# A change to a kernel

A Trainium2 kernel in raw Bass. Each change is traced through the code before it is run; then its result is given, and at the end why.

## The inputs

From the reference program:

~~~python
D_MODEL = 1024
BATCH = 1
SEQ = 512
DEPTH = 2
DEC_BATCH = 8
DEC_SEQ = 4
PAST_LEN = 2048
PAGE_SIZE = 128
N_META = 16
N_ATTN = (DEPTH + 1) // 2
N_SSM = DEPTH // 2
WINDOW = 128
BLOCK = WINDOW
HEAD_DIM = 128
ATTN_WIDTH = 2 * D_MODEL
N_HEADS = ATTN_WIDTH // HEAD_DIM
N_KV_HEADS = 4
GQA_GROUP = N_HEADS // N_KV_HEADS
ATTN_PROJ = ATTN_WIDTH + 2 * N_KV_HEADS * HEAD_DIM + ATTN_WIDTH
D_INNER = 2 * D_MODEL
SSM_HEAD_DIM = 64
SSM_HEADS = D_INNER // SSM_HEAD_DIM
D_STATE = 128
SSM_GROUPS = 4
CONV_W = 4
CONV_DIM = D_INNER + 2 * SSM_GROUPS * D_STATE
SSM_PROJ = D_INNER + CONV_DIM + SSM_HEADS
SSM_CHUNK = 128
EPS = 1e-6
kernel_name = "swa_sink_mamba2_interleaved_step"
_drawn_inputs = setup_inputs
def setup_inputs(seed: int = 0) -> dict:
    key = jax.random.key(seed)
    ks = jax.random.split(key, 24)
    f32 = jnp.float32
    w_buf = min(WINDOW, PAST_LEN)
    nrm = lambda k, shape, s=1.0: jax.random.normal(k, shape, f32) * s
    dt0 = jnp.exp(jax.random.uniform(ks[15], (N_SSM, SSM_HEADS), f32) * (math.log(0.1) - math.log(0.001)) + math.log(0.001))
    return {
        "x_prompt": nrm(ks[0], (BATCH, SEQ, D_MODEL)),
        "x_sample": nrm(ks[1], (DEC_BATCH, DEC_SEQ, D_MODEL)),
        "cache_k": nrm(ks[2], (N_ATTN, DEC_BATCH, w_buf, N_KV_HEADS, HEAD_DIM)),
        "cache_v": nrm(ks[3], (N_ATTN, DEC_BATCH, w_buf, N_KV_HEADS, HEAD_DIM)),
        "state_conv": nrm(ks[4], (N_SSM, DEC_BATCH, CONV_W - 1, CONV_DIM)),
        "state_ssm": nrm(ks[5], (N_SSM, DEC_BATCH, SSM_HEADS, SSM_HEAD_DIM, D_STATE), 0.1),
        "meta_tokens": nrm(ks[6], (N_META, D_MODEL)),
        "norm_w": 1.0 + nrm(ks[7], (DEPTH, D_MODEL), 0.02),
        "w_attn_in": nrm(ks[8], (N_ATTN, D_MODEL, ATTN_PROJ), D_MODEL ** -0.5),
        "q_norm_w": 1.0 + nrm(ks[9], (N_ATTN, HEAD_DIM), 0.02),
        "k_norm_w": 1.0 + nrm(ks[10], (N_ATTN, HEAD_DIM), 0.02),
        "attn_sinks": nrm(ks[11], (N_ATTN, N_HEADS), 0.5),
        "w_attn_out": nrm(ks[12], (N_ATTN, ATTN_WIDTH, D_MODEL), ATTN_WIDTH ** -0.5),
        "w_ssm_in": nrm(ks[13], (N_SSM, D_MODEL, SSM_PROJ), D_MODEL ** -0.5),
        "conv_w": nrm(ks[14], (N_SSM, CONV_W, CONV_DIM), CONV_W ** -0.5),
        "conv_b": nrm(ks[16], (N_SSM, CONV_DIM), 0.01),
        "dt_bias": dt0 + jnp.log(-jnp.expm1(-dt0)),
        "a_log": jnp.log(jax.random.uniform(ks[17], (N_SSM, SSM_HEADS), f32, 1.0, 16.0)),
        "d_skip": 1.0 + nrm(ks[18], (N_SSM, SSM_HEADS), 0.02),
        "ssm_norm_w": 1.0 + nrm(ks[19], (N_SSM, D_INNER), 0.02),
        "w_ssm_out": nrm(ks[20], (N_SSM, D_INNER, D_MODEL), D_INNER ** -0.5),
    }
def setup_inputs(seed=0):
    import zlib
    import numpy as np
    out = dict(_drawn_inputs(seed))
    spreads = {}
    factors = {'q_norm_w': 8.0,
     'attn_sinks': 64.0,
     'conv_b': 3.328,
     'd_skip': 15.302,
     'ssm_norm_w': 12.419}
    for name, (base, spread) in spreads.items():
        noise = np.random.default_rng([zlib.crc32(name.encode()), seed]).standard_normal(out[name].shape)
        drawn = base * np.exp(spread * noise) if base else spread * noise
        out[name] = __import__('jax').numpy.asarray(drawn.astype(out[name].dtype))
    for name, factor in factors.items():
        out[name] = (out[name] * factor).astype(out[name].dtype)
    return out
~~~

## The kernel

This version passes the check below. Parts that the changes do not touch are left out, as marked.

~~~python
from contextlib import ExitStack
import numpy as np
import concourse.bass as bass
from concourse import mybir
F32 = mybir.dt.float32
F32R = mybir.dt.float32r
ACT = mybir.ActivationFunctionType
ALU = mybir.AluOpType
P = 128
D_MODEL, SEQ, N_META, DEC_B, DEC_S = 1024, 512, 16, 8, 4
PROMPT = N_META + SEQ
SAMPLE = DEC_B * DEC_S
T = PROMPT + SAMPLE
HALF = T // 2
GROUPS = 4
HEADS = 4
WIDTH = HEADS * P
# ... lines 18 to 24 left out
UNITS = len(ORDER)
STAGES = 2 * GROUPS
HALO = 3
SEG = HALO + DEC_S
CONV_IN = HALO + PROMPT + DEC_B * SEG
# ... lines 30 to 39 left out
C_ID, C_MASK, C_CAUS, C_SMASK, C_LAST, C_BTOK, C_BEND, C_RESET, C_SATT = np.cumsum(
# ... lines 41 to 66 left out
def plan():
    slabs, halves = [], []
    def add(kind, stage, count, tiles_per_slab, first=0):
# ... lines 70 to 90 left out
def build(nc, x_prompt, x_sample, cache_k, cache_v, state_conv, state_ssm, meta_tokens, norm_w,
# ... lines 92 to 95 left out
    slab_no = {key: n for n, key in enumerate(slabs)}
# ... lines 97 to 135 left out
    with ctx:
# ... lines 137 to 195 left out
        xc = at("xc", [P, HEADS, T])
# ... lines 197 to 210 left out
        sT = [at(f"sT{i}", [P, WIDTH]) for i in range(2)]
# ... lines 212 to 216 left out
        last = at("last", [P, 3, P], offset=where["sT0"])
# ... lines 218 to 227 left out
        conv_tok = at("conv_tok", [24, 768], offset=where["xw"])
# ... lines 229 to 238 left out
        pS = ctx.enter_context(nc.psum_tensor("pS", [P, 2, 512], F32))
        pT_ = ctx.enter_context(nc.psum_tensor("pT_", [P, 2, 512], F32))
        pO = ctx.enter_context(nc.psum_tensor("pO", [P, 2, 512], F32))
        flat = lambda t: t[:, :, :].rearrange("p a b -> p (a b)")
        fS, fT, fO = flat(pS), flat(pT_), flat(pO)
        misc = pO[:, 1, :]
        def sem(name):
            return ctx.enter_context(nc.semaphore(name))
# ... lines 247 to 256 left out
        sqx_ready, ssx_done, rs_ready = sem("sqx_ready"), sem("ssx_done"), sem("rs_ready")
# ... lines 258 to 261 left out
        s_done, soft_a, exp_done, p_ready = sem("s_done"), sem("soft_a"), sem("exp_done"), sem("p_ready")
        t_done, pt_ready, pv_done, o_ready = sem("t_done"), sem("pt_ready"), sem("pv_done"), sem("o_ready")
        silu_ready, og_ready, og_hi, og_lo = sem("silu_ready"), sem("og_ready"), sem("og_hi"), sem("og_lo")
        dve_step, act_step = sem("dve_step"), sem("act_step")
# ... lines 266 to 269 left out
        ci_in, hal_tr, conv_done, act_ready = sem("ci_in"), sem("hal_tr"), sem("conv_done"), sem("act_ready")
# ... lines 271 to 273 left out
        ec_ready, yoff_read = sem("ec_ready"), sem("yoff_read")
# ... lines 275 to 278 left out
        seg_done, l_done, m_done = sem("seg_done"), sem("l_done"), sem("m_done")
        a_done, xw_done, b_done = sem("a_done"), sem("xw_done"), sem("b_done")
        st_done, d_done = sem("st_done"), sem("d_done")
        sn_in = [sem(f"sn_in{i}") for i in range(STATE_SLOTS)]
# ... lines 283 to 288 stand in the diff
        yt_done, yout_ready = sem("yt_done"), sem("yout_ready")
        y_out = [sem(f"y_out{i}") for i in range(2)]
        ident = cst[:, C_ID:C_ID + P]
        conv_wc = lambda tap, tile: par[:, tap * 24 + tile:tap * 24 + tile + 1]
# ... lines 293 to 315 left out
        def part_of(part):
            return slice(EARLY, T) if part else slice(0, EARLY)
        block = ctx.enter_context(nc.Block())
        @block.sync
        def _(sp):
# ... lines 321 to 324 left out
            def load_slabs(upto):
                while issued[0] < upto:
                    n = issued[0]
                    if n >= RAW_SLOTS:
                        sp.wait_ge(w_hi, n - RAW_SLOTS + 1)
                        sp.wait_ge(w_lo, n - RAW_SLOTS + 1)
                    dst = slab_view(raw[n % RAW_SLOTS], slabs[n][0])
                    for c0, w, src in slab_source(n):
                        sp.dma_start(dst[:, :, c0:c0 + w], src).then_inc(w_raw[n % RAW_SLOTS], 16)
                    issued[0] += 1
            load_slabs(2)
# ... lines 336 to 356 left out
            for s in range(GROUPS):
                load_slabs(slab_no[("gate", s, 1)] + 1)
# ... lines 359 to 368 left out
                load_slabs(slab_no[("gate", s, 1)] + 2)
# ... lines 370 to 377 left out
            load_slabs(slab_no[("x", GROUPS, 0)] + 1)
# ... lines 379 to 382 left out
            for g in range(GROUPS):
# ... lines 384 to 386 left out
                else:
                    sp.wait_ge(rs_ready, 2)
                for c0, w, d0 in ((g * WIDTH, WIDTH, 0), (2048 + g * P, P, WIDTH), (2560 + g * P, P, WIDTH + P)):
                    sp.dma_start(conv_tok[:, d0:d0 + w], sc[:, c0:c0 + w]).then_inc(ci_in, 16)
# ... lines 391 to 393 left out
                    u = DEC_B * g + b
                    if u >= STATE_SLOTS:
                        sp.wait_ge(sn_out[u % STATE_SLOTS], 16 * (u // STATE_SLOTS))
                    sp.dma_start(s_in[u % STATE_SLOTS][:, :, :], rows(state_ssm, b)).then_inc(sn_in[u % STATE_SLOTS], 16)
# ... lines 398 to 403 stand in the diff
                    load_slabs(slab_no[("x", s, 1)] + 1)
                    sp.wait_ge(a_ready, 1)
                    sp.dma_start(a_scratch, aT[:, :]).then_inc(a_out, 16)
                load_slabs(slab_no[("z", s, 1)] + 1)
# ... lines 408 to 412 left out
                load_slabs(slab_no[("z", s, 1)] + 2)
# ... lines 414 to 419 left out
                load_slabs(min(slab_no[("z", s, 1)] + 4, len(slabs)))
            sp.wait_ge(fs_ready, GROUPS)
            sp.dma_start(final_dst(GROUPS - 1), sT[0][:, :].rearrange("p (t n) -> p t n", t=HEADS)).then_inc(fs_out, 16)
# ... lines 423 to 438 left out
        def _(pool):
# ... lines 440 to 443 left out
            def split_lo(upto):
                while done[0] < upto:
# ... lines 446 to 450 left out
                    for c in range(0, m, LO_PIECE):
                        piece = slice(c, c + LO_PIECE)
                        ins = pool.tensor_tensor(w_lo_buf[n % LO_SLOTS][:, piece], raw[n % RAW_SLOTS][:, piece],
# ... lines 454 to 456 left out
            def decay_state(g, u):
                if u >= 2:
                    pool.wait_ge(b_done, UNITS * g + u + 1)
                    pool.wait_ge(st_done, 5 * g + u - 1)
                    k = ORDER[u] - 1
# ... lines 462 to 467 stand in the diff
                if k > 1:
                    pool.wait_ge(sx_ready, k - 1)
                first = sqx[0] if k == 1 else xsum
                pool.tensor_tensor(xsum[:, :], first[:, :], sqx[k % 2][:, :], ALU.add).then_inc(sx_ready, 1)
                if k == 5:
                    split_lo(slab_no[("dt", GROUPS, 0)] + 1)
            for g in range(GROUPS):
                s = GROUPS + g
                split_lo(slab_no[("z", s, 1)] + 1)
                for u, c in enumerate(ORDER):
                    n = LEN[c]
                    if u == (2 if g + 1 < GROUPS else 5):
                        split_lo(slab_no[("z", s, 1)] + 2)
# ... lines 481 to 484 left out
                        a_j = tok2[0:n, 1, c, SSM_H * g:SSM_H * (g + 1)].unsqueeze(2).to_broadcast([n, SSM_H, n])
                        pool.tensor_tensor(e, e, a_j, ALU.subtract).then_inc(seg_done, 1)
                    decay_state(g, u - 1)
# ... lines 488 to 493 stand in the diff
            done = [0]
            steps = [0]
            def link(ins):
                steps[0] += 1
                ins.then_inc(act_step, 1)
                act.wait_ge(act_step, steps[0])
            def split_hi(count=1):
                for _ in range(count):
# ... lines 502 to 506 left out
                    act.activation(w_hi_buf[n % HI_SLOTS][:, 0:m], raw[n % RAW_SLOTS][:, 0:m],
                                   ACT.Copy).then_inc(w_hi, 1)
# ... lines 509 to 511 left out
            act.dma_start(ident, consts[:, C_ID:C_ID + P]).then_inc(s_ident, 16)
# ... lines 513 to 529 left out
            def norm_scale(layer):
                act.wait_ge(ssx_done, layer + 1)
                v = rs[:, :].rearrange("p (h t) -> p h t", h=2)
                sums = pO[:, :, 0:HALF] if layer else fO[:, X_AT:X_AT + T].rearrange("p (h t) -> p h t", h=2)
                link(act.activation(v, sums, ACT.Ln, bias=eps[:, 0:1], scale=1.0 / D_MODEL))
                act.activation(v, v, ACT.Exp, scale=-0.5).then_inc(rs_ready, 1)
            act.wait_ge(par_tr, 1)
            act.activation(par[:, 0:122], misc[:, 0:122], ACT.Copy).then_inc(par_ready, 1)
            act.activation(par[:, 122:154], misc[:, 128:160], ACT.Copy).then_inc(par_ready, 1)
# ... lines 539 to 548 left out
            for k in range(KM):
                act.wait_ge(x_tr, k + 1)
                src = fS if k % 2 == 0 else fT
                act.activation(x[:, k, :], src[:, X_AT:X_AT + T], ACT.Copy).then_inc(x_ready, 1)
# ... lines 553 to 564 left out
            def exps(s, u):
                c, v = ORDER[u], UNITS * s + u
                n, cc = LEN[c], colsum(c)
                act.wait_ge(soft_a, v + 1)
# ... lines 569 to 580 left out
            def copy_pT(s, u):
# ... lines 582 to 585 left out
                if c == 5:
                    act.activation(pT[:, 0:1024], fT[:, :], ACT.Copy)
                    act.activation(pT[0:32, 1024:1152], misc[0:32, 64:192], ACT.Copy).then_inc(pt_ready, 1)
                elif c == 0:
                    act.activation(pT[0:16, 0:64], fT[0:16, 0:64], ACT.Copy).then_inc(pt_ready, 1)
                elif c == 1:
                    act.activation(pT[0:16, 0:512], fT[0:16, 0:512], ACT.Copy)
                    act.activation(pT[:, 512:1024], fT[:, 512:1024], ACT.Copy).then_inc(pt_ready, 1)
                else:
                    act.activation(pT[:, 0:1024], fT[:, :], ACT.Copy).then_inc(pt_ready, 1)
            def copy_o(s, u):
# ... lines 597 to 601 left out
                act.activation(o[:, :, COL[c]:COL[c] + n],
                               pO[:, 0, 0:4 * n].rearrange("p (h n) -> p h n", h=HEADS),
                               ACT.Copy).then_inc(o_ready, 1)
            for s in range(GROUPS):
# ... lines 606 to 627 left out
                act.activation(tok[0:32, 7, :], fT[0:32, 896:1024], ACT.Copy).then_inc(tok_ready, 1)
# ... lines 629 to 653 left out
                for h in range(HEADS):
                    act.wait_ge(og_ready, 4 * s + h + 1)
                    act.activation(og_hi1[:, h, :], gate[:, h, :], ACT.Copy).then_inc(og_hi, 1)
# ... lines 657 to 659 left out
            act.activation(aneg[:, :], aexp[:, :], ACT.Copy, scale=-1.0).then_inc(neg_a, 1)
# ... lines 661 to 669 left out
            link(act.activation(t2[:, :], t1[:, :], ACT.Abs))
            act.activation(t2[:, :], t2[:, :], ACT.Exp, scale=-1.0).then_inc(dt_e, 1)
            act.wait_ge(dt_u, 1)
            link(act.activation(t4[:, :], t3[:, :], ACT.Ln))
            act.activation(aT[:, :], t4[:, :], ACT.Exp, scale=-1.0).then_inc(dt_ln, 1)
            split_hi()
            def silu_conv(g, i):
# ... lines 677 to 680 left out
                dst = bc[:, i, :] if i < 2 else xc[:, i - 2, :]
                b = conv_bc(conv_tile(g, i))
                act.activation(dst[:, 0:PROMPT], cv[k % 2][:, 0:PROMPT], ACT.Silu, bias=b)
                act.activation(dst[:, PROMPT:T].rearrange("p (b s) -> p b s", b=DEC_B),
                               cv[k % 2][:, PROMPT + HALO:CONV_IN].rearrange("p (b s) -> p b s", s=SEG)[:, :, 0:DEC_S],
                               ACT.Silu, bias=b).then_inc(act_ready, 1)
            def skip(g):
# ... lines 688 to 692 left out
                for t in range(HEADS):
                    act.activation(y[:, t, :], xc[:, t, :], ACT.Copy,
# ... lines 695 to 706 left out
            def load_ec(g, u):
# ... lines 708 to 710 left out
                elif g:
                    act.wait_ge(d_done, 5 * (g - 1) + u + 2)
                src = a_scratch[SSM_H * g:SSM_H * (g + 1), COL[c]:COL[c] + P].rearrange("(t e) n -> e t n", e=2)
# ... lines 714 to 719 stand in the diff
                    act.activation(y_hi[:, t, part_of(part)], z[:, t, part_of(part)], ACT.Copy).then_inc(og_hi, 1)
            for g in range(GROUPS):
                s = GROUPS + g
                silu_conv(g, 0)
                if g:
                    high_y(g - 1, 0)
                    split_hi()
                silu_conv(g, 1)
# ... lines 728 to 733 stand in the diff
                silu_conv(g, 3)
                split_hi(1 if g else 2)
                silu_conv(g, 4)
# ... lines 737 to 742 left out
                act.activation(conv_new[:, :], fT[0:27, 0:768], ACT.Copy).then_inc(cn_new, 1)
                exp_tables()
                if g == 0:
                    act.wait_ge(last_ready, 1)
                    act.activation(ealast[:, :, :].rearrange("p c h -> p (c h)"),
                                   last[:, 0:2, :].rearrange("p a b -> p (a b)")[:, 0:160], ACT.Exp)
                    act.activation(dec_s[:, :, :].rearrange("p t b -> p (t b)"), last[:, 2, :], ACT.Exp)
                    act.activation(ea_s[:, :, :].rearrange("p t b -> p (t b)"), pO[:, 0, :], ACT.Exp)
# ... lines 751 to 765 left out
                for b in range(DEC_B):
                    ins = act.activation(bmask[:, b, :], b_parts[:, :].bitcast(F32), ACT.Copy,
                                         scale=cst[0:STACK, C_BTOK + b:C_BTOK + b + 1])
                ins.then_inc(bmask_ready, 1)
                for b in range(DEC_B):
# ... lines 771 to 781 left out
                    act.activation(sT[b % 2][:, :], pO[:, b % 2, :], ACT.Copy).then_inc(sT_ready, 1)
# ... lines 783 to 795 left out
                def square_y(part):
                    for t in range(HEADS):
                        act.wait_ge(yz_ready, 8 * g + 4 * part + t + 1)
                        act.activation(xc[:, t, part_of(part)], z[:, t, part_of(part)], ACT.Square).then_inc(sqy_ready, 1)
                def scale_y(part):
                    act.wait_ge(ssy_done, 2 * g + part + 1)
                    v = rg[:, part_of(part)]
                    n = T - EARLY if part else EARLY
                    link(act.activation(v, pS[:, part, 0:n], ACT.Ln, bias=eps[:, 0:1], scale=1.0 / WIDTH))
                    act.activation(v, v, ACT.Exp, scale=-0.5).then_inc(rg_ready, 1)
# ... lines 806 to 809 left out
                if g + 1 < GROUPS:
                    split_hi()
                else:
                    high_y(g, 0)
# ... lines 814 to 821 stand in the diff
                if t >= 2:
                    act.wait_ge(y_out[t % 2], 32 * (t // 2))
                src = fS if t % 2 == 0 else fT
                act.activation(yout[t % 2][:, 0:4, :].rearrange("p c d -> p (c d)"), src[:, 0:512], ACT.Copy)
                act.activation(yout[t % 2][0:32, 4, :], src[0:32, 512:640], ACT.Copy).then_inc(yout_ready, 1)
        @block.tensor
        def _(pe):
            def project(kind, s, tile, half):
                j = half_no[(kind, s, tile, half)]
                per = per_slab[kind]
                n = slab_no[(kind, s, tile // per)]
                if tile % per == 0 and half == 0:
                    pe.wait_ge(w_hi, n + 1)
                    pe.wait_ge(w_lo, n + 1)
                if j >= 2:
                    pe.wait_ge(p_evac, j - 1)
                hi = slab_view(w_hi_buf[n % HI_SLOTS], kind)
                lo = slab_view(w_lo_buf[n % LO_SLOTS], kind)
                cols = slice((tile % per) * P, (tile % per + 1) * P)
                tk = slice(half * HALF, (half + 1) * HALF)
                if kind == "out":
                    depth = HEADS
                    a_hi, a_lo = (og_hi1, og_lo1) if s < GROUPS else (y_hi, y_lo)
                else:
                    depth = KM
                    a_hi, a_lo = h_hi, h_lo
                dst = pp[:, j % 2, 0:HALF]
                for k in range(depth):
                    if kind == "out":
                        if tile == 0 and (half == 0 or s >= GROUPS):
                            done = 4 * s if s < GROUPS else 4 * GROUPS + 8 * (s - GROUPS) + 4 * half
                            pe.wait_ge(og_hi, done + k + 1)
                            pe.wait_ge(og_lo, done + k + 1)
                    elif (kind, s) == ("dt", GROUPS) and half == 0:
                        pe.wait_ge(h_ready, KM + k + 1)
                    pe.matmul(dst, hi[:, k, cols], a_hi[:, k, tk], start=(k == 0), stop=False)
                    pe.matmul(dst, hi[:, k, cols], a_lo[:, k, tk], start=False, stop=False)
                    mm = pe.matmul(dst, lo[:, k, cols], a_hi[:, k, tk], start=False, stop=(k == depth - 1))
                mm.then_inc(p_done, 1)
            def tile_of(kind, s, tile):
                for half in range(2):
                    project(kind, s, tile, half)
            def sum_tokens():
                for c in SQUARE_ORDER:
                    n = LEN[c]
                    pe.wait_ge(tsq_ready, SQUARE_ORDER.index(c) + 1)
                    mm = pe.matmul(fO[:, X_AT + COL[c]:X_AT + COL[c] + n], ssum[0:n, c:c + 1].to_broadcast([n, P]),
                                   ident[0:n, 0:n], start=True, stop=True)
# ... lines 870 to 876 left out
            def first_tile():
                hi, lo = slab_view(w_hi_buf[0], "kv"), slab_view(w_lo_buf[0], "kv")
                tk = [slice(half * HALF, (half + 1) * HALF) for half in range(2)]
# ... lines 880 to 898 left out
            pe.transpose(misc[:, 128:160], partok[0:32, 1, :], ident[0:32, 0:32]).then_inc(par_tr, 1)
# ... lines 900 to 921 left out
            def scores(s, u):
# ... lines 923 to 928 left out
                if v:
                    pe.wait_ge(soft_a, v)
# ... lines 931 to 986 left out
            for s in range(GROUPS):
# ... lines 988 to 994 left out
                if s:
                    pe.wait_ge(soft_a, UNITS * s)
# ... lines 997 to 1017 left out
                pe.transpose(fT[0:32, 896:1024], kT[:, PROMPT:T], ident).then_inc(tok_tr, 1)
                if s == 0:
                    pe.wait_ge(rs_ready, 1)
# ... lines 1021 to 1048 left out
            def part_a(g, u):
# ... lines 1050 to 1052 left out
                if u == 0:
                    pe.wait_ge(act_ready, 6 * (g + 1))
                    if g:
                        pe.wait_ge(fs_ready, g)
# ... lines 1057 to 1065 left out
            def start_states(g, fill):
# ... lines 1067 to 1074 left out
                for pair in range(DEC_B // 2):
                    for b in (2 * pair, 2 * pair + 1):
# ... lines 1077 to 1082 left out
                        else:
                            pe.wait_ge(d_done, 5 * g)
                            pe.wait_ge(st_done, 5 * g)
                        for t in range(HEADS):
                            mm = pe.transpose(pO[:, b % 2, t * P:(t + 1) * P], s_in[w % STATE_SLOTS][:, t, :], ident)
                        mm.then_inc(str_done, 1)
                    for i in range(2):
# ... lines 1090 to 1094 left out
                        for t in (2 * i, 2 * i + 1):
                            mm = pe.matmul(pS[:, i, (t % 2) * 256:(t % 2 + 1) * 256], x_parts[:, t * P:(t + 1) * P],
                                           bmask[:, 2 * pair:2 * pair + 2, :], start=True, stop=True)
                        mm.then_inc(outer_done, 1)
                    if pair in fill:
                        project("z", GROUPS + g, *fill[pair])
                    y_of(2 * pair)
                    y_of(2 * pair + 1)
            def part_b(g, u):
# ... lines 1104 to 1120 left out
                if c:
                    pe.wait_ge(st_done, 5 * g + u - 1)
                    if u >= 3:
                        pe.wait_ge(yoff_read, 4 * g + u - 2)
                    for t in range(HEADS):
                        pe.matmul(pO[:, 1, t * P:(t + 1) * P], state[:, t * P:(t + 1) * P], bc[:, 1, cols],
                                  start=True, stop=True)
                if u == 1:
                    pe.wait_ge(sT_ready, DEC_B * (g + 1))
# ... lines 1130 to 1139 stand in the diff
                pe.wait_ge(rg_ready, 2 * (g + 1))
                for t in range(HEADS):
                    mm = pe.transpose(pS[:, 1, t * P:(t + 1) * P], state[:, t * P:(t + 1) * P], ident)
                mm.then_inc(fs_tr, 1)
            for g in range(GROUPS):
                s = GROUPS + g
                if g == 0:
# ... lines 1147 to 1167 stand in the diff
                    for i, src in enumerate((dtT, aT)):
                        for c in range(6):
                            mm = pe.transpose(pS[0:LEN[c], 1, i * 192 + c * 32:i * 192 + c * 32 + 32],
                                              src[:, COL[c]:COL[c] + LEN[c]], ident[0:32, 0:32])
                    mm.then_inc(dt_tr, 1)
                project("x", s, 2, 1)
                project("x", s, 3, 0)
                if g == 0:
                    pe.wait_ge(dt_tok, 3)
                    pe.wait_ge(decin_ready, 1)
                    pe.matmul(pS[:, 1, 0:128], ident[:, P - 1:P].to_broadcast([P, P]),
                              tok2[:, 1, 1:5, :], start=True, stop=True)
                    pe.matmul(pS[:, 1, 128:160], ident[0:16, 15:16].to_broadcast([16, P]),
                              tok2[0:16, 1, 0, :], start=True, stop=True)
                    pe.matmul(pS[0:32, 1, 160:192], cst[0:32, C_LAST:C_LAST + 32], tok2[0:32, 1, 5, :],
                              start=True, stop=True)
                    pe.wait_ge(rs_ready, 2)
                    for i in range(2):
                        pe.matmul(pO[64 * i:64 * i + 64, 0, :], ones[0:32, 0:64], ea_in[:, i, :, :],
                                  start=True, stop=True)
                    for i in range(2):
                        mm = pe.matmul(pS[64 * i:64 * i + 64, 1, 256:384], ones[0:32, 0:64],
                                       dec_in[:, i, :, :], start=True, stop=True)
                    mm.then_inc(last_done, 1)
                project("x", s, 3, 1)
                if g:
                    for t in range(8):
                        tile_of("out", s - 1, t)
                part = [(t, half) for t in range(4) for half in range(2)]
                project("z", s, *part.pop(0))
# ... lines 1198 to 1202 left out
                for i in range(6):
                    mm = pe.transpose(fT[0:27, i * P:(i + 1) * P], cn[:, i, :], ident)
                mm.then_inc(cn_tr, 1)
                part_a(g, 0)
                project("z", s, *part.pop(0))
                start_states(g, {pair: part.pop(0) for pair in fill_pairs(g)})
                part_b(g, 0)
                part_a(g, 1)
                project("z", s, *part.pop(0))
                for u in range(2, UNITS):
                    part_a(g, u)
                    part_b(g, u - 1)
                    if part:
                        project("z", s, *part.pop(0))
                    elif g + 1 < GROUPS:
                        project("bc", s + 1, 0, u - 4)
# ... lines 1219 to 1227 stand in the diff
                dst = fS if t % 2 == 0 else fT
                if t == 0:
                    pe.wait_ge(fs_ready, GROUPS)
                if t == 1:
# ... lines 1232 to 1234 left out
                for c in range(1, 5):
                    pe.transpose(dst[:, (c - 1) * P:c * P], x[:, t, COL[c]:COL[c] + P], ident)
                pe.transpose(dst[0:32, 512:640], x[:, t, PROMPT:T], ident).then_inc(yt_done, 1)
            for t in range(8):
                tile_of("out", STAGES - 1, t)
# ... lines 1240 to 1245 left out
        def _(dve):
            steps = [0]
            def link(ins):
                steps[0] += 1
                ins.then_inc(dve_step, 1)
                dve.wait_ge(dve_step, steps[0])
            def split_x(layer, k):
                link(dve.tensor_scalar(h_hi[:, k, :], x[:, k, :], norm_c(layer, k), None, ALU.mult))
# ... lines 1254 to 1259 left out
            def scaled(dst, kind, s, tile, parts=(0, 1)):
                for half in parts:
                    tk = slice(half * HALF, (half + 1) * HALF)
                    dve.tensor_tensor(dst[:, tk], bank(kind, s, tile, half), rs[:, tk],
                                      ALU.mult).then_inc(p_evac, 1)
            def add_out(s, tile):
                for half in range(2):
                    tk = slice(half * HALF, (half + 1) * HALF)
                    dve.tensor_tensor(x[:, tile, tk], x[:, tile, tk], bank("out", s, tile, half),
                                      ALU.add).then_inc(p_evac, 1)
# ... lines 1270 to 1273 left out
            dve.wait_ge(rs_ready, 1)
            def soft_max(s, u):
# ... lines 1276 to 1302 left out
                dve.tensor_tensor(ds[0:n, b, 0:w], sink, msk[0:n, 0:w], ALU.subtract).then_inc(soft_a, 1)
# ... lines 1304 to 1314 left out
            for s in range(GROUPS):
# ... lines 1316 to 1329 left out
                def evac_gate():
                    t, half = rest.pop(0)
                    tk = slice(half * HALF, (half + 1) * HALF)
# ... lines 1333 to 1370 left out
            for k in (KM - 2, KM - 1):
                dve.wait_ge(sqx_ready, k + 1)
                dve.wait_ge(sx_ready, k - 1)
                dve.tensor_tensor(xsum[:, :], xsum[:, :], sqx[k % 2][:, :], ALU.add).then_inc(sx_ready, 1)
            dve.wait_ge(rs_ready, 2)
            dve.memset(rb[0][:, 0:HALO], 0.0)
            dve.memset(rb[1][:, 0:HALO], 0.0)
            link(dve.memset(rb[2][:, 0:HALO], 0.0))
            dve.wait_ge(s_late, 64)
            dve.wait_ge(p_done, tile_done("dt", GROUPS, 0))
            for half in range(2):
                tk = slice(half * HALF, (half + 1) * HALF)
                link(dve.tensor_tensor(t1[:, tk], bank("dt", GROUPS, 0, half)[0:32], rs[0:32, tk], ALU.mult))
                dve.tensor_scalar(t1[:, tk], t1[:, tk], dtb[:, :], None, ALU.add).then_inc(p_evac, 1)
            def dt_first():
                dve.wait_ge(dt_e, 1)
                link(dve.tensor_scalar(t3[:, :], t2[:, :], 1.0, None, ALU.add))
                dve.tensor_scalar(dtT[:, :], t3[:, :], -1.0, None, ALU.add).then_inc(dt_u, 1)
            def dt_second():
                dve.wait_ge(dt_u, 1)
                link(dve.tensor_tensor(dtT[:, :], t2[:, :], dtT[:, :], ALU.subtract))
                dve.wait_ge(dt_ln, 1)
                link(dve.tensor_tensor(dtT[:, :], dtT[:, :], aT[:, :], ALU.mult))
            def dt_third():
                link(dve.tensor_tensor(dtT[:, :], dtT[:, :], t4[:, :], ALU.add))
                link(dve.scalar_tensor_tensor(dtT[:, :], t1[:, :], 0.0, dtT[:, :], ALU.max, ALU.add))
                dve.wait_ge(neg_a, 1)
                link(dve.tensor_scalar(t1[:, :], dtT[:, :], aneg[:, :], None, ALU.mult))
                dve.tensor_tensor_scan(aT[:, :], cst[0:32, C_RESET:C_RESET + T], t1[:, :], 0.0,
                                       ALU.mult, ALU.add).then_inc(a_ready, 1)
            def conv_in(g, i, half):
                r = rb[i % 3]
                kind, tile = ("bc", i) if i < 2 else ("x", i - 2)
                new = r[:, HALO + PROMPT:CONV_IN].rearrange("p (b s) -> p b s", s=SEG)
                b = bank(kind, GROUPS + g, tile, half)
                if half == 0:
                    if 6 * g + i >= 3:
                        dve.wait_ge(conv_done, 6 * g + i - 2)
                    dve.tensor_tensor(r[:, HALO:HALO + HALF], b, rs[:, 0:HALF], ALU.mult).then_inc(p_evac, 1)
                    return
                m = PROMPT - HALF
                dve.tensor_tensor(r[:, HALO + HALF:HALO + PROMPT], b[:, 0:m], rs[:, HALF:PROMPT], ALU.mult)
                dve.tensor_tensor(new[:, :, HALO:SEG], b[:, m:HALF].rearrange("p (b s) -> p b s", b=DEC_B),
                                  rs[:, PROMPT:T].rearrange("p (b s) -> p b s", b=DEC_B),
                                  ALU.mult).then_inc(p_evac, 1)
            def conv_tap(g, i, tap):
                k = 6 * g + i
                r, w, ct = rb[i % 3], cv[k % 2], conv_tile(g, i)
                if tap == 0:
# ... lines 1420 to 1426 stand in the diff
                    if i == 0 and g:
                        dve.wait_ge(cn_tr, g)
                    dve.tensor_copy(cn[:, at_, 0:HALO], r[:, PROMPT:PROMPT + HALO])
                    dve.tensor_copy(cn[:, at_, HALO:27].rearrange("p (b s) -> p b s", b=DEC_B), new[:, :, DEC_S:SEG])
                    link(dve.tensor_scalar(w[:, 0:CONV_OUT], r[:, 0:CONV_OUT], conv_wc(0, ct), None, ALU.mult))
                    return
                ins = dve.scalar_tensor_tensor(w[:, 0:CONV_OUT], r[:, tap:tap + CONV_OUT], conv_wc(tap, ct),
                                               w[:, 0:CONV_OUT], ALU.mult, ALU.add)
                if tap < 3:
                    link(ins)
# ... lines 1437 to 1441 left out
            def conv_last(g):
                i, k = 5, 6 * g + 5
                r, w, ct = rb[i % 3], cv[k % 2], conv_tile(g, i)
                new = r[:, HALO + PROMPT:CONV_IN].rearrange("p (b s) -> p b s", s=SEG)
                def taps(c0, c1):
                    ins = dve.tensor_scalar(w[:, c0:c1], r[:, c0:c1], conv_wc(0, ct), None, ALU.mult)
                    for tap in range(1, 4):
                        link(ins)
                        ins = dve.scalar_tensor_tensor(w[:, c0:c1], r[:, tap + c0:tap + c1], conv_wc(tap, ct),
                                                       w[:, c0:c1], ALU.mult, ALU.add)
# ... lines 1452 to 1458 stand in the diff
                dve.wait_ge(p_evac, half_no[("x", GROUPS + g, 3, 1)] + 1)
                dve.tensor_copy(cn[:, 3, 0:HALO], r[:, PROMPT:PROMPT + HALO])
                dve.tensor_copy(cn[:, 3, HALO:27].rearrange("p (b s) -> p b s", b=DEC_B), new[:, :, DEC_S:SEG])
                taps(HALF, CONV_OUT).then_inc(conv_done, 1)
# ... lines 1463 to 1470 left out
            def prepare(g, u):
# ... lines 1472 to 1480 left out
                if c == 5:
                    dve.tensor_copy(b_parts[32:64, :], pS[0:n, 0, P:2 * P])
                    link(dve.tensor_copy(b_parts[0:32, :], pS[0:n, 0, P:2 * P]))
                    dve.tensor_tensor(b_parts[64:96, :], pS[0:n, 0, P:2 * P], b_parts[0:32, :].bitcast(F32),
                                      ALU.subtract).then_inc(b_ready, 1)
                    link(dve.tensor_tensor(dtw[:, :], tok2[0:n, 0, c, hs], wend[0:n, c, hs], ALU.mult))
                    link(dve.tensor_tensor(heads(xw[0:n, b, :], n), heads(pS[0:n, 1, :], n), per_head(dtw[:, :], n),
                                           ALU.mult))
                    dve.tensor_copy(x_parts[64:96, :], xw[0:n, b, :])
                    link(dve.tensor_copy(x_parts[0:32, :], xw[0:n, b, :]))
                    dve.tensor_tensor(x_parts[32:64, :], xw[0:n, b, :], x_parts[0:32, :].bitcast(F32), ALU.subtract)
                    dve.tensor_tensor(cbm[0:n, b, 0:n], pS[0:n, 0, 0:n], mask, ALU.mult)
                    dve.tensor_tensor(heads(xdt[0:n, b, :], n), heads(pS[0:n, 1, :], n),
                                      per_head(tok2[0:n, 0, c, hs], n), ALU.mult).then_inc(xw_done, 1)
                    return
                if c:
                    dve.tensor_tensor(cbm[0:n, b, 0:n], pS[0:n, 0, 0:n], mask, ALU.mult)
                dve.tensor_copy(btok[0:n, b, :], pS[0:n, 0, P:2 * P])
                link(dve.tensor_tensor(heads(xdt[0:n, b, :], n), heads(pS[0:n, 1, :], n),
# ... lines 1500 to 1510 left out
            def new_state(g, u):
# ... lines 1512 to 1515 left out
                if c == 0:
                    if g:
                        dve.wait_ge(fs_tr, g)
                    dve.tensor_copy(state[:, :], pO[:, 0, :]).then_inc(st_done, 1)
                    return
                dve.wait_ge(decayed, 4 * g + u - 1)
                dve.tensor_tensor(state[:, :], state[:, :], pO[:, 0, :], ALU.add).then_inc(st_done, 1)
            def add_skip(g, u):
# ... lines 1524 to 1529 left out
                if c == 5:
# ... lines 1531 to 1534 left out
                    dve.tensor_tensor(y[:, :, cols], y[:, :, cols], y_start[:, :, :], ALU.add).then_inc(d_done, 1)
# ... lines 1536 to 1538 left out
                dve.tensor_tensor(e, e, of(pO[:, 1, :]), ALU.mult).then_inc(yoff_read, 1)
                dve.wait_ge(yoff_read, 4 * g + u - 1)
                link(dve.tensor_tensor(e, e, of(pT_[:, v % 2, :]), ALU.add))
                dve.tensor_tensor(y[:, :, cols], y[:, :, cols], e, ALU.add).then_inc(d_done, 1)
            def gate_y(g, part):
                dve.wait_ge(d_done, 5 * (g + 1) - 1 + part)
                tk = part_of(part)
                for t in range(HEADS):
                    dve.wait_ge(silu_ready, 4 * (GROUPS + g) + t + 1)
                    dve.tensor_tensor(z[:, t, tk], z[:, t, tk], y[:, t, tk], ALU.mult).then_inc(yz_ready, 1)
            def norm_y(g, part):
                tk = part_of(part)
                dve.wait_ge(rg_ready, 2 * g + part + 1)
                dve.wait_ge(yz_ready, 8 * g + 4 * part + 4)
# ... lines 1553 to 1555 left out
            def low_y(g, part):
                tk, done = part_of(part), 8 * g + 4 * part
# ... lines 1558 to 1562 left out
            for g in range(GROUPS):
# ... lines 1564 to 1612 left out
                if g == 0:
# ... lines 1614 to 1619 left out
                    for i in range(2):
# ... lines 1621 to 1623 left out
                        ins = dve.tensor_tensor(dec_in[:, i, :, :], a_s.unsqueeze(2).to_broadcast([32, 16, DEC_B]),
# ... lines 1625 to 1637 left out
                part = [(t, half) for t in range(4) for half in range(2)]
                def evac_z():
                    t, half = part.pop(0)
                    tk = slice(half * HALF, (half + 1) * HALF)
                    dve.tensor_tensor(z[:, t, tk], bank("z", s, t, half), rs[:, tk], ALU.mult).then_inc(p_evac, 1)
# ... lines 1643 to 1648 left out
                for pair in range(DEC_B // 2):
                    for i in range(2):
                        dve.wait_ge(outer_done, DEC_B * g + 2 * pair + i + 1)
                        for b in (2 * pair, 2 * pair + 1):
                            for t in (2 * i, 2 * i + 1):
                                st = s_in[(DEC_B * g + b) % STATE_SLOTS][:, t, :]
                                c0 = (t % 2) * 256 + (b % 2) * P
                                ins = dve.scalar_tensor_tensor(st, st, dec_s[:, 4 * g + t, b:b + 1],
# ... lines 1657 to 1708 left out
~~~

## The check

Each version is built for the chip and then run in the instruction-level simulator with its race detector on. The run must end, and the outputs must be finite and agree with the reference within bounds. A version can fail by a data race, a semaphore race, a deadlock, NaN or inf, wrong values, a read of memory that it has not written, or a refusal by the build. The simulator fills memory that was never written with NaN and refuses most reads of bytes that still belong to an earlier tile.

## Change 1, to the kernel above

~~~diff
--- before.py
+++ after.py
@@ -283,6 +283,7 @@
         sn_out = [sem(f"sn_out{i}") for i in range(STATE_SLOTS)]
         str_done, sT_ready, outer_done, sn_done, yo_done = (
             sem(n) for n in ("str_done", "sT_ready", "outer_done", "sn_done", "yo_done"))
+        sqy_sum, ysum_ready = sem("sqy_sum"), sem("ysum_ready")
         yz_ready, sqy_ready, ssy_done, rg_ready, yn_ready = (
             sem(n) for n in ("yz_ready", "sqy_ready", "ssy_done", "rg_ready", "yn_ready"))
         fs_tr, fs_ready, fs_out = sem("fs_tr"), sem("fs_ready"), sem("fs_out")
@@ -398,6 +399,7 @@
                 for b in range(STATE_SLOTS):
                     load_state(b)
                 if g:
+                    load_slabs(slab_no[("out", s - 1, 0)] + 1)
                     sp.wait_ge(fs_ready, g)
                     sp.dma_start(final_dst(g - 1), sT[0][:, :].rearrange("p (t n) -> p t n", t=HEADS)).then_inc(fs_out, 16)
                 if g == 0:
@@ -462,6 +464,12 @@
                     st = state[:, :].rearrange("p (e d) -> p e d", e=SSM_H)
                     by = ealast[:, k, SSM_H * g:SSM_H * (g + 1)].unsqueeze(2).to_broadcast([P, SSM_H, 64])
                     pool.tensor_tensor(st, st, by, ALU.mult).then_inc(decayed, 1)
+            def add_squares(g, part):
+                tk = part_of(part)
+                pool.wait_ge(sqy_ready, 8 * g + 4 * part + 4)
+                pool.tensor_tensor(xc[:, 0:2, tk], xc[:, 0:2, tk], xc[:, 2:4, tk], ALU.add).then_inc(sqy_sum, 1)
+                pool.wait_ge(sqy_sum, 2 * g + part + 1)
+                pool.tensor_tensor(xc[:, 0, tk], xc[:, 0, tk], xc[:, 1, tk], ALU.add).then_inc(ysum_ready, 1)
             split_lo(slab_no[("out", GROUPS - 1, 1)] + 1)
             for k in range(1, KM - 2):
                 pool.wait_ge(sqx_ready, k + 1)
@@ -488,6 +496,9 @@
                     if u == 4 and g + 1 < GROUPS:
                         split_lo(slab_no[("z", s, 1)] + 3)
                 decay_state(g, UNITS - 1)
+                if g + 1 < GROUPS:
+                    for part in range(2):
+                        add_squares(g, part)
             split_lo(len(slabs))
         @block.scalar
         def _(act):
@@ -714,6 +725,9 @@
                 for i in range(2):
                     act.dma_start(ec[u % 2][64 * i:64 * i + 64, :, :],
                                   src[i].partition_broadcast(64)).then_inc(ec_in[u % 2], 16)
+            def keep_state(g):
+                act.wait_ge(fs_tr, g + 1)
+                act.activation(sT[0][:, :], pS[:, 1, :], ACT.Copy).then_inc(fs_ready, 1)
             def high_y(g, part):
                 for t in range(HEADS):
                     act.wait_ge(yn_ready, 8 * g + 4 * part + t + 1)
@@ -728,6 +742,7 @@
                 if g:
                     high_y(g - 1, 1)
                     split_hi()
+                    keep_state(g - 1)
                 silu_conv(g, 2)
                 if g:
                     split_hi()
@@ -814,8 +829,8 @@
                 scale_y(1)
                 if g + 1 == GROUPS:
                     high_y(g, 1)
-                act.wait_ge(fs_tr, g + 1)
-                act.activation(sT[0][:, :], pS[:, 1, :], ACT.Copy).then_inc(fs_ready, 1)
+                if g + 1 == GROUPS:
+                    keep_state(g)
             assert done[0] == len(slabs), (done[0], len(slabs))
             for t in range(KM):
                 act.wait_ge(yt_done, t + 1)
@@ -1130,10 +1145,14 @@
                 pe.matmul(pO[:, 0, :], btok[0:n, v % 2, :], xw[0:n, v % 2, :], start=True, stop=True).then_inc(b_done, 1)
             def sum_y(g, part):
                 tk = part_of(part)
-                for t in range(HEADS):
-                    pe.wait_ge(sqy_ready, 8 * g + 4 * part + t + 1)
+                last = g + 1 == GROUPS
+                for t in range(HEADS if last else 1):
+                    if last:
+                        pe.wait_ge(sqy_ready, 8 * g + 4 * part + t + 1)
+                    else:
+                        pe.wait_ge(ysum_ready, 2 * g + part + 1)
                     mm = pe.matmul(pS[:, part, 0:T - EARLY if part else EARLY], ones[:, :], xc[:, t, tk],
-                                   start=(t == 0), stop=(t == HEADS - 1))
+                                   start=(t == 0), stop=(not last or t == HEADS - 1))
                 mm.then_inc(ssy_done, 1)
             def final_state(g):
                 pe.wait_ge(st_done, 5 * (g + 1))
@@ -1147,21 +1166,24 @@
                     tile_of("bc", s, 0)
                 pe.wait_ge(ci_in, 48 * (g + 1))
                 if g:
-                    pe.wait_ge(rg_ready, 2 * g - 1)
+                    pe.wait_ge(st_done, 5 * g)
                 else:
-                    pe.wait_ge(soft_a, UNITS * GROUPS)
+                    pe.wait_ge(rs_ready, 2)
                 for i in range(6):
-                    mm = pe.transpose(pS[:, 0, i * 24:(i + 1) * 24], conv_tok[:, i * P:(i + 1) * P], ident[0:24, 0:24])
+                    mm = pe.transpose(pO[:, 0, i * 24:(i + 1) * 24], conv_tok[:, i * P:(i + 1) * P], ident[0:24, 0:24])
                 mm.then_inc(hal_tr, 1)
                 if g == 0:
                     tile_of("bc", s, 1)
                 project("x", s, 0, 0)
                 if g:
-                    sum_y(g - 1, 1)
+                    sum_y(g - 1, 0)
                 project("x", s, 0, 1)
                 if g:
+                    sum_y(g - 1, 1)
+                project("x", s, 1, 0)
+                if g:
                     final_state(g - 1)
-                tile_of("x", s, 1)
+                project("x", s, 1, 1)
                 project("x", s, 2, 0)
                 if g == 0:
                     pe.wait_ge(a_ready, 1)
@@ -1219,9 +1241,10 @@
                 if g + 1 < GROUPS:
                     project("bc", s + 1, 1, 0)
                 part_b(g, UNITS - 1)
-                sum_y(g, 0)
                 if g + 1 < GROUPS:
                     project("bc", s + 1, 1, 1)
+                else:
+                    sum_y(g, 0)
             sum_y(GROUPS - 1, 1)
             def result(t):
                 pe.wait_ge(p_evac, tile_done("out", STAGES - 1, t))
@@ -1420,7 +1443,7 @@
                     new = r[:, HALO + PROMPT:CONV_IN].rearrange("p (b s) -> p b s", s=SEG)
                     dve.wait_ge(hal_tr, g + 1)
                     at_ = [4, 5][i] if i < 2 else i - 2
-                    link(dve.tensor_copy(new[:, :, 0:HALO], pS[:, 0, at_ * 24:(at_ + 1) * 24].rearrange(
+                    link(dve.tensor_copy(new[:, :, 0:HALO], pO[:, 0, at_ * 24:(at_ + 1) * 24].rearrange(
                         "p (b s) -> p b s", b=DEC_B)))
                     if k >= 2:
                         dve.wait_ge(act_ready, k - 1)
@@ -1452,7 +1475,7 @@
                     return ins
                 conv_in(g, i, 0)
                 dve.wait_ge(act_ready, k - 1)
-                dve.tensor_copy(new[:, :, 0:HALO], pS[:, 0, 3 * 24:4 * 24].rearrange("p (b s) -> p b s", b=DEC_B))
+                dve.tensor_copy(new[:, :, 0:HALO], pO[:, 0, 3 * 24:4 * 24].rearrange("p (b s) -> p b s", b=DEC_B))
                 dve.wait_ge(p_evac, half_no[("x", GROUPS + g, 3, 0)] + 1)
                 taps(0, HALF)
                 conv_in(g, i, 1)
~~~

### Trace

1. Hunks in order.
 - Semaphores `sqy_sum` and `ysum_ready` are added.
 - SP loads slabs up to `("out", s - 1, 0)` before its `fs_ready` wait.
 - Pool gains `add_squares`, which folds `xc[:, 0:4, tk]` into `xc[:, 0, tk]`.
 - Pool calls it for both parts when g is 0 to 2.
 - ACT gains `keep_state`, which copies pS bank 1 to `sT[0]`.
 - ACT calls it for g-1 after the second early `split_hi()` of iteration g.
 - At the end of an iteration ACT calls it for g = 3 only.
 - `sum_y` issues one matmul for g < 3, gated by `ysum_ready`.
 - PE puts the conv halo transposes in pO bank 0 instead of pS bank 0, waiting `st_done` 5g or, at g = 0, `rs_ready` 2.
 - `sum_y(g-1, 0)` moves in among the x projections, and `sum_y(g-1, 1)` and `final_state(g-1)` each move one projection later there.
 - `sum_y(g, 0)` stays at the end only for g = 3.
 - DVE reads the halo from pO in `conv_tap` and `conv_last`.

2. `add_squares` legality. The operands are xc tiles in SBUF, with no PSUM operand, so GpSimd may run it. The first add increments `sqy_sum`, and Pool waits for `2 * g + part + 1` before the second add reads its result. The counts are 1, 2 for g = 0 and 5, 6 for g = 2. The wait `sqy_ready >= 8*g + 4*part + 4` covers four squares, as `square_y` gives four per part. The shapes `xc[:, 0:2, tk]` and `xc[:, 2:4, tk]` match.

3. `sum_y` for g < 3. One pass runs, t = 0, with `start=True` and `stop=(not last ...)` = True. The matmul reads `xc[:, 0, tk]` after `ysum_ready` 2g+part+1. For g = 3 four matmuls run, with start only at t = 0 and stop only at t = 3. Could `silu_conv(g, 2)` overwrite xc tile 0 before that read? ACT first passes `high_y(g-1, 1)`, which waits `yn_ready`. DVE's `norm_y` waits `rg_ready` 2(g-1)+2, and `scale_y` waits `ssy_done`. The chain closes through `act.wait_ge(ssy_done, 2 * g + part + 1)`.

4. `sT[0]` and `last`. `last` shares `sT0`, but `keep_state` runs first in iteration 1, after ACT read `last` in iteration 0. pS bank 1 for the state transposes: `final_state` waits `rg_ready` 2(g+1), so the sums there were read. At g-1 = 0 the wait is 2, given by `scale_y(1)`.

5. The halo's new home at g = 0. Six transposes write `pO[:, 0, i*24:(i+1)*24]`, columns 0 to 143 on all 128 partitions. Tile 3, which DVE uses for i = 5, occupies columns 72 to 95. The previous contents, the layer sums in `pO[:, :, 0:HALF]`, are read by ACT in `norm_scale`. `rs_ready` 2 is incremented by the second activation, after `link` of the first, so the start of the lifetime is covered.

6. The end of that lifetime. Who next writes pO bank 0 at g = 0? After `project("x", s, 3, 0)` PE runs `pe.wait_ge(dt_tok, 3)`, `pe.wait_ge(decin_ready, 1)` and `pe.wait_ge(rs_ready, 2)`. It then issues `pe.matmul(pO[64 * i:64 * i + 64, 0, :], ones[0:32, 0:64], ea_in[:, i, :, :], start=True, stop=True)` for i = 0, 1. That covers all 512 columns and all 128 partitions, so columns 72 to 95 are overwritten. Before the change the halo was in pS bank 0, while the neighbouring matmuls in this block write pS bank 1 and pO bank 0, so they did not meet.

7. Does one of those waits imply that DVE has read tile 3's halo? The read is in `conv_last`: `conv_in(g, i, 0)`, a wait on `act_ready` k-1 = 4, then `dve.tensor_copy(new[:, :, 0:HALO], pO[:, 0, 3 * 24:4 * 24]...)`. Later in the same function comes `conv_in(g, i, 1)`, which evacuates bank ("x", 3, 1). PE issues `project("x", s, 3, 1)` only after the ea matmuls and so after `decin_ready`. The lines that increment `decin_ready` are left out, but its name and the `dec_in` build place it in DVE's `if g == 0` block.

8. Could DVE build `dec_in` after `conv_last(0)`? Then `conv_last` would need x 3 1, PE would need `decin_ready`, and the two would block each other already in the passing kernel. So `decin_ready` comes before `conv_last(0)` on DVE's queue. The same argument holds for `dt_tok`. `rs_ready` 2 is older still. None can stand for the tile 3 halo read.

9. Other possible orderings. The `p_evac` wait inside `project("x", s, 3, 0)` concerns j-1 earlier halves, all before the evacuation of that half itself. The halo read follows that evacuation. `project("x", s, 3, 1)` follows the overwriting matmuls and cannot protect them. Nothing printed orders PE's write after DVE's read of the same bytes. With the write first, the halo of x tile 3 holds decay sums; with the two together it is also a TensorE write against a VectorE read in one bank and quadrant, which the Trainium skill's PSUM page calls a collision with no arbitration.

10. For g of 1 or more the ea block is absent. The next bank 0 writers are the `start_states` transposes, and `part_a(g, 0)` waits `act_ready` 6(g+1) first, which follows `conv_done` of tile 5. That case closes.

11. ACT slab order, iteration g to g+1. `sum_y(g, 0)` now follows `project("x", s+1, 0, 0)`, which waits `w_hi` for x slab 0. `scale_y(0)` must stand in the left-out lines 806 to 809, since the last group's `high_y(g, 0)` at the else branch needs it. The closing `split_hi()` comes after it. Which slab is that?

12. It is not bc(s+1): the old PE projected bc before `sum_y(g, 0)`, so bc had to be split earlier. If it is x slab 0, ACT waits `ssy_done` 2g+1, PE waits `w_hi`, and they hang. If it is x slab 1, the two early splits before `keep_state` are out 0 and out 1. SP is asked only up to out 0 before `fs_ready`, so a hang also looms unless a left-out load reaches further. Either comes at the end of group 0 or later, after step 9's accesses.

13. Ranking. The unordered pair in pO bank 0 at g = 0 exists on every schedule and is met first. The slab cycle is later and rests partly on unprinted split counts. The forecast is that the race detector reports the ea matmul against `conv_last`'s halo copy.

Verdict before the run: it fails with a data race (chance of passing: 4 in 100).

### Result

The version failed with a data race.

~~~text
PsumBankConflict: PSUM bank conflict (core 0): PE WRITE(pO) and the earlier DVE READ(pO) both use PSUM bank 6, partitions 0-31, and nothing orders them: the earlier instruction is DVE instruction #696 and engine PE is only synchronized with DVE instructions through #693.
Prior Instruction I-11606 : DVE TensorCopy wait:S[hal_tr]>=1 out=[dt.float32@rb1_112_set+531:[[587, 128], [7, 8], [1, 3]]] in=[dt.float32@pO_set+48:[[1024, 128], [1, 24]]]  update:S[dve_step]++1
Current Instruction I-6651 :  PE Matmult wait:S[rs_ready]>=2 out=[dt.float32@pO_set:[[1024, 64], [1, 512]]] in=[dt.float32@ea_in_157_set:[[1024, 32], [1, 512]], dt.float32@ones_62_set:[[128, 32], [1, 64]]] start_tensor_calc=True stop_tensor_calc=True tile_size=(32, 64) tile_position=(0, 0) 
~~~

## Trying a fix

Steps 6 and 9 found this fault, but DVE #696 reads `pO_set+48`, tile 2's halo in `conv_tap(0, 4, 0)`, beyond the ordered #693; I-6651 is the `ea_in` matmul. The halo needs a bank untouched at g = 0: pS bank 0, as before, covering tile 3 too.

~~~diff
--- before.py
+++ after.py
@@ -1169,7 +1169,8 @@
                     pe.wait_ge(st_done, 5 * g)
                 else:
-                    pe.wait_ge(rs_ready, 2)
+                    pe.wait_ge(soft_a, UNITS * GROUPS)
+                halo = pO if g else pS
                 for i in range(6):
-                    mm = pe.transpose(pO[:, 0, i * 24:(i + 1) * 24], conv_tok[:, i * P:(i + 1) * P], ident[0:24, 0:24])
+                    mm = pe.transpose(halo[:, 0, i * 24:(i + 1) * 24], conv_tok[:, i * P:(i + 1) * P], ident[0:24, 0:24])
                 mm.then_inc(hal_tr, 1)
                 if g == 0:
@@ -1444,5 +1445,6 @@
                     dve.wait_ge(hal_tr, g + 1)
                     at_ = [4, 5][i] if i < 2 else i - 2
-                    link(dve.tensor_copy(new[:, :, 0:HALO], pO[:, 0, at_ * 24:(at_ + 1) * 24].rearrange(
+                    halo = pO if g else pS
+                    link(dve.tensor_copy(new[:, :, 0:HALO], halo[:, 0, at_ * 24:(at_ + 1) * 24].rearrange(
                         "p (b s) -> p b s", b=DEC_B)))
                     if k >= 2:
@@ -1476,5 +1478,6 @@
                 conv_in(g, i, 0)
                 dve.wait_ge(act_ready, k - 1)
-                dve.tensor_copy(new[:, :, 0:HALO], pO[:, 0, 3 * 24:4 * 24].rearrange("p (b s) -> p b s", b=DEC_B))
+                halo = pO if g else pS
+                dve.tensor_copy(new[:, :, 0:HALO], halo[:, 0, 3 * 24:4 * 24].rearrange("p (b s) -> p b s", b=DEC_B))
                 dve.wait_ge(p_evac, half_no[("x", GROUPS + g, 3, 0)] + 1)
                 taps(0, HALF)
~~~

At g = 0 the halo and its `soft_a` wait are those of the passing kernel, and the ea matmuls no longer meet it. For later groups pO bank 0 stays free until `start_states`, after `act_ready`. No count changes. The larger risk is a hidden deadlock: `scale_y(0)` now depends on `project("x", s + 1, 0, 0)`, and the splits before `keep_state` depend on SP's load limit; both rest partly on left-out lines. Chance of passing: 62 in 100.

The patched version deadlocked.

~~~text
DeadlockException: Deadlock detected!
simulate(): machine quiescent with 9 timeline(s) still parked — deadlock:
  Core 0: ACT waits for SP, SP waits for ACT.
  Core 0: ACT is stuck at I-2007 (EventSemaphore, just before kernel.py:518): w_raw0 (Sem111) is 368 and must be >= 384. SP I-448 (DMACopy, kernel.py:334) would add 16, but comes 2 instructions after I-445, where SP is stuck; 10 more instructions would add to it.
  Core 0: SP is stuck at I-445 (DMACopy, kernel.py:404): fs_ready (Sem220) is 0 and must be >= 1. ACT I-2010 (Activation, kernel.py:730) would add 1, but comes 2 instructions after I-2007, where ACT is stuck; 3 more instructions would add to it.
[cut]
~~~

### A second try, on top of the first

The first fault is gone; another that it hid now shows. ACT is stuck at I-2007 for `w_raw0` 384, just ahead of I-2010 in `keep_state(0)`, likely in the second early `split_hi()` of iteration 1. SP stands at I-445 for `fs_ready` 1, and its I-448, which would feed `w_raw0`, comes behind it. Step 12 named this case: the two early splits likely take out 0 and out 1, while the added line loads only out 0. ACT formerly raised `fs_ready` at the end of iteration 0, before these splits; moving the copy into `keep_state` set the cycle off. A repair has to issue every slab that ACT splits before `keep_state` ahead of SP's wait. Raising the limit to out 1 does so and leaves the moved copy in place. The message is cut after SP's entry.

~~~diff
--- before.py
+++ after.py
@@ -400,5 +400,5 @@
                     load_state(b)
                 if g:
-                    load_slabs(slab_no[("out", s - 1, 0)] + 1)
+                    load_slabs(slab_no[("out", s - 1, 1)] + 1)
                     sp.wait_ge(fs_ready, g)
                     sp.dma_start(final_dst(g - 1), sT[0][:, :].rearrange("p (t n) -> p t n", t=HEADS)).then_inc(fs_out, 16)
~~~

SP issues out 1 before `fs_ready`, so ACT can pass the second split and reach `keep_state`; PE's `final_state` waits for nothing that follows it. The raw-slot waits of out 1 were met in the passing kernel while ACT stood at that same split, so they should not close a new cycle. The run already passed `scale_y` of group 0. What remains is a later race over the moved sums or the PSUM banks, in lines not printed. Chance of passing: 82 in 100.

The patched version passed the check.

The runs confirm both mends together; the bank choice passed only with the load limit, and no chip ran the patched version. It cures both faults, giving up the halo's move at g = 0 and storing the state behind out 1's load. "A repair has to issue every slab" is false: `keep_state(g - 1)` before the second early `split_hi()` would also break the cycle. The first try's "The halo needs a bank untouched at g = 0" is too strong as well: the ea matmuls ordered after the last halo copy would also remove the race. That the split takes out 1 was a guess at left-out lines.

## Why change 1 failed

Two rules decide the case. The first, that accesses by two engines to one PSUM bank and quadrant must be ordered, stands in the Trainium skill's PSUM page and in the first message. The passing kernel kept the halos in pS bank 0, which this block's small matmuls do not write. A chip is exposed too: a late copy reads decay sums, and an overlap is a `PSUM_COLLISION`.

The second is that a queue must not wait for an event that itself needs a DMA behind that wait on the same queue. Before the change ACT raised `fs_ready` ahead of the next iteration's early splits, though `final_state` already followed that iteration's first x projections. A chip's queues would hang on the same cycle.

The trace in hindsight. The forecast was right. Step 6 decided it, with step 9's missing order. Step 13 is false in "the ea matmul against `conv_last`'s halo copy": the message names the `conv_tap` copy for i = 4, columns 48 to 71. Steps 7 to 9 examined only tile 3, columns 72 to 95.

Steps 7, 11 and 12 leaned on left-out lines. Step 12's second branch was a real hang: the second run showed it as soon as the race was gone. Its first branch, x slab 0 split too late, is not altered by either patch, so the pass of the patched version speaks against it. Step 13 placed the slab cycle behind the race, and the runs bear that out.

To carry over. When PSUM scratch moves to another bank, list every other access to the new bank in the same quadrants, the later writes of the scratch's own writer included, wherever it stands, and check that it is ordered against every access to the scratch by another engine and, where it writes the scratch's columns, that it comes either before the scratch is written or after the last read of every piece of the scratch, not just one piece. When a semaphore's producer moves later in its queue, check that nothing the producer now waits for is issued behind a wait on that semaphore.
